# A change to a kernel

A Trainium2 kernel in Tile. Each change is traced through the code before it is run; then its result is given, and at the end why.

## The inputs

From the reference program:

~~~python
D_MODEL = 1024
BATCH = 1
SEQ = 1024
DEPTH = 1
HGRN_EXPAND = 128
HGRN_WIDTH = D_MODEL
HGRN_HEADS = HGRN_WIDTH // HGRN_EXPAND
HGRN_HEAD_V = HGRN_WIDTH // HGRN_HEADS
HGRN_CHUNK = 16
POOL_WINDOWS = (2, 4, 8, 16)
POOL_GROUPS = len(POOL_WINDOWS)
POOL_WIDTH = D_MODEL
POOL_GROUP_DIM = POOL_WIDTH // POOL_GROUPS
D_FF = 4 * D_MODEL
IN_COLS = 4 * HGRN_WIDTH + POOL_WIDTH + 2 * D_MODEL
DEEPNORM_ALPHA = (2.0 * DEPTH) ** 0.25
DEEPNORM_BETA = (8.0 * DEPTH) ** -0.25
LN_EPS = 1e-5
RMS_EPS = 1e-6
kernel_name = "hgrn2_multiscale_pool_gated_hybrid_deepnorm"
_drawn_inputs = setup_inputs
def setup_inputs(seed: int = 0) -> dict:
    key = jax.random.key(seed)
    ks = jax.random.split(key, 15)
    f32 = jnp.float32
    nrm = lambda k, s: jax.random.normal(k, s, f32)
    return {
        "x": nrm(ks[0], (BATCH, SEQ, D_MODEL)),
        "w_in": nrm(ks[1], (DEPTH, D_MODEL, IN_COLS)) * D_MODEL ** -0.5,
        "lb_logits": nrm(ks[2], (DEPTH + 1, HGRN_WIDTH)) * 0.5,
        "hgrn_norm_g": 1.0 + 0.05 * nrm(ks[3], (DEPTH, HGRN_WIDTH)),
        "w_a": nrm(ks[4], (DEPTH, HGRN_WIDTH, D_MODEL)) * HGRN_WIDTH ** -0.5,
        "w_pool": nrm(ks[5], (DEPTH, POOL_GROUPS, POOL_GROUP_DIM, POOL_GROUP_DIM)) * POOL_GROUP_DIM ** -0.5,
        "pool_scale": 1.0 + 0.05 * nrm(ks[6], (DEPTH, POOL_WIDTH)),
        "w_out": nrm(ks[7], (DEPTH, D_MODEL, D_MODEL)) * (D_MODEL ** -0.5) * DEEPNORM_BETA,
        "ln1_g": 1.0 + 0.05 * nrm(ks[8], (DEPTH, D_MODEL)),
        "ln1_b": 0.02 * nrm(ks[9], (DEPTH, D_MODEL)),
        "w_up": nrm(ks[10], (DEPTH, D_MODEL, D_FF)) * D_MODEL ** -0.5,
        "w_down": nrm(ks[11], (DEPTH, D_FF, D_MODEL)) * (D_FF ** -0.5) * DEEPNORM_BETA,
        "ln2_g": 1.0 + 0.05 * nrm(ks[12], (DEPTH, D_MODEL)),
        "ln2_b": 0.02 * nrm(ks[13], (DEPTH, D_MODEL)),
    }
def setup_inputs(seed=0):
    import zlib
    import numpy as np
    out = dict(_drawn_inputs(seed))
    spreads = {}
    factors = {'lb_logits': 6.24, 'hgrn_norm_g': 8.0, 'pool_scale': 4.593, 'ln1_b': 2.727, 'ln2_b': 2.755}
    for name, (base, spread) in spreads.items():
        noise = np.random.default_rng([zlib.crc32(name.encode()), seed]).standard_normal(out[name].shape)
        drawn = base * np.exp(spread * noise) if base else spread * noise
        out[name] = __import__('jax').numpy.asarray(drawn.astype(out[name].dtype))
    for name, factor in factors.items():
        out[name] = (out[name] * factor).astype(out[name].dtype)
    return out
~~~

## The kernel

This version passes the check below. Parts that the changes do not touch are left out, as marked.

~~~python
import math
from contextlib import ExitStack, nullcontext
import concourse.bass as bass
import concourse.tile as tile
from concourse import mybir
from concourse.masks import make_identity
from concourse._compat import with_exitstack
F32 = mybir.dt.float32
F32R = mybir.dt.float32r
U32 = mybir.dt.uint32
AF = mybir.ActivationFunctionType
ALU = mybir.AluOpType
_TC = dict(schedule_with_timeline_sim=True)
P = 128
S = 1024
D = 1024
FF = 4096
KT = D // P
HEADS = 8
HALF = 512
CH = HALF // P
SUB = 16
# ... lines 23 to 28 stand in the diff
RMS_EPS = 1e-6
QSCALE = float(P) ** -0.5
PSUM = bass.MemoryType.PSUM
# ... lines 32 to 50 left out
):
    nc = tc.nc
    V, A, G, PE = nc.vector, nc.scalar, nc.gpsimd, nc.tensor
    x2, out2 = x[0], out[0]
    w_in, w_a, w_out, w_up, w_down, w_pool = (
        t[0] for t in (w_in, w_a, w_out, w_up, w_down, w_pool)
    )
    const = ctx.enter_context(tc.tile_pool(name="const", bufs=1))
    pp = ctx.enter_context(tc.tile_pool(name="pp", bufs=4, space=PSUM))
    hd = ctx.enter_context(tc.tile_pool(name="hd", bufs=1, space=bass.MemoryType.DRAM))
    stat = ctx.enter_context(tc.tile_pool(name="stat", bufs=1))
# ... lines 62 to 70 stand in the diff
        return f"{s}_{seq[0]}"
    def act_tile():
        return act.tile([P, 2, HALF], F32R, tag="act", name=nm("act"))
    def ps_tile(tag="pj", bufs=4):
# ... lines 75 to 95 stand in the diff
            PE.matmul(ps, wh, xh, start=i == 0, stop=False)
            PE.matmul(ps, wh, xl, start=False, stop=False)
            PE.matmul(ps, wl, xh, start=False, stop=i == n - 1)
    def split_act(src):
        t = act_tile()
        hi, lo = t[:, 0], t[:, 1]
# ... lines 102 to 107 stand in the diff
    G.memset(cmask, 1.0)
    G.affine_select(
        out=cmask, in_=cmask, compare_op=ALU.is_ge, fill=0.0, base=0,
        pattern=[[1, P]], channel_multiplier=-1,
    )
    eps_rms = const.tile([P, 1], F32, name="eps_rms")
    G.memset(eps_rms, RMS_EPS)
    eps_ln = const.tile([P, 1], F32, name="eps_ln")
    G.memset(eps_ln, LN_EPS)
# ... lines 117 to 153 stand in the diff
    e01 = const.tile([P, 16], F32, name="e01")
    V.tensor_max(lb, prm[:, 0:8], prm[:, 8:16])
    V.tensor_sub(e01[:, 0:8], prm[:, 0:8], lb)
    V.tensor_sub(e01[:, 8:16], prm[:, 8:16], lb)
    A.activation(e01, e01, AF.Exp)
    V.tensor_add(lb, e01[:, 0:8], e01[:, 8:16])
# ... lines 160 to 246 stand in the diff
            T2 = T.rearrange("p (b e) -> p b e", e=2)
            p32 = small("p32", [P, CH, 4])
            p32f = p32.rearrange("p c b -> p (c b)")
            G.tensor_mul(p32f, T2[:, :, 0], T2[:, :, 1])
# ... lines 251 to 263 left out
            G.tensor_copy(ek[:, :, 1], p64[:, :, 1])
            G.tensor_mul(ek[:, :, 0], p64[:, :, 1], p32[:, :, 1])
            V.tensor_mul(q, q, fd)
            kc = tt("tD")
# ... lines 268 to 292 stand in the diff
                PE.transpose(pt[:, c * P : (c + 1) * P], ke[:, c * P : (c + 1) * P], ident)
            ket = tt("tH")
# ... lines 295 to 301 stand in the diff
                if state is None and c == 0:
                    V.tensor_copy(o, ds[:, 0:P])
                else:
                    prev = state[:, 3 * P :] if c == 0 else st[:, (c - 1) * P : c * P]
                    V.scalar_tensor_tensor(o, prev, dec[:, c : c + 1], ds[:, c * P : (c + 1) * P], ALU.mult, ALU.add)
            sc = ps_tile("hg", 2)
# ... lines 308 to 317 left out
            for c in range(CH):
                for b in (0, 2):
                    lo = c * P + b * 32
                    PE.matmul(
# ... lines 322 to 328 stand in the diff
            )
            o = ps_tile("hg", 2)
# ... lines 331 to 337 stand in the diff
            ss = small("ss", [P, CH])
            on = tt("tH")
            for c in range(CH):
                w = slice(c * P, (c + 1) * P)
# ... lines 342 to 344 left out
            for c in range(CH):
                w = slice(c * P, (c + 1) * P)
                A.activation(on[:, w], o[:, w], AF.Copy, scale=ss[:, c : c + 1])
            pt = ps_tile("tr", 2)
# ... lines 349 to 453 stand in the diff
        mv = stat.tile([P, 4], F32, tag="lmv", name=nm("lmv"), bufs=4)
        mean, rstd = mv[:, 0:1], mv[:, 2:3]
        V.bn_aggr(mv[:, 0:2], st)
        A.activation(rstd, mv[:, 1:2], AF.Sqrt, bias=eps_ln)
        if fast:
            parts = [slice(i, i + D // fast) for i in range(0, D, D // fast)]
# ... lines 460 to 466 left out
        V.tensor_scalar(mv[:, 3:4], mean, rstd, -1.0, ALU.mult, ALU.mult)
        A.activation(t, t, AF.Identity, bias=mv[:, 3:4], scale=rstd)
        V.tensor_mul(t, t, gamma)
# ... lines 470 to 541 stand in the diff
                r[t] = rows.tile([P, D], F32, tag="rows", name=nm("r"))
                st1[t] = stat_tile()
                nc.sync.dma_start(out=r[t], in_=x2[t * P : (t + 1) * P, :])
            ps = ps_tile()
# ... lines 546 to 557 left out
        for cc in range(2):
            for t in range(CH):
                mix(t, cc)
        first_tokens()
        for t in range(CH, 8):
            for cc in range(2):
# ... lines 564 to 583 stand in the diff
    def down_rows(b, out):
        rows_of = w_down[b * M * 2 * P : (b + 1) * M * 2 * P, :].rearrange("(n s p) c -> s p n c", s=2, p=P)
        def load(s, n, behind):
# ... lines 587 to 589 left out
    with tc.tile_pool(name="up", bufs=1, side="right", reuse_waits="tile") as up:
        n_c = [0]
        def c_tile():
# ... lines 593 to 599 stand in the diff
                w_load[:] = [nc.sync.dma_start(
                    out=t.rearrange("p k n c -> p k (n c)"),
                    in_=w_up[kh * HALF : (kh + 1) * HALF, i * 2 * P : (i + 1) * 2 * P].rearrange("(k p) c -> p k c", p=P),
                )]
                raw += [t[:, :, 0], t[:, :, 1]]
            return raw
        def w_part(src):
            return split(src, lambda: up.tile([P, CH, P], F32R, tag="w", name=nm("w"), bufs=12))
        def w_diff(a, b):
            t = up.tile([P, CH, P], F32, tag="t", name=nm("t"), bufs=3)
            V.tensor_sub(t, a, b)
            return t
        def copied(ps):
            t = c_tile()
            A.copy(t, ps)
            return t
        def added(a, ps):
            V.tensor_add(a, a, ps)
            return a
        def relu2(t, src):
            A.activation(t, src, AF.Relu)
# ... lines 621 to 649 stand in the diff
                nc.sync.dma_start(out=hid[i][slot], in_=t)
            s1 = c_tile()
            V.tensor_add(s1, h21, h22)
# ... lines 653 to 657 left out
            s2 = c_tile()
            V.tensor_sub(s2, s1, h11)
            put(2, s2)
            s4 = c_tile()
# ... lines 662 to 669 left out
        t1, t2 = f(act_tile()), [f(act_tile()) for _ in range(2)]
# ... lines 671 to 693 left out
        banks = [[ps_tile() for _ in range(CH)], [ps_tile(tag, 2) for tag in ("hg", "hg", "tr", "tr")]]
        ws = ws0
        def step(b, name, slot, chain, fresh):
            ops = []
            for g in range(2):
# ... lines 699 to 701 left out
                b11, b12, b21, b22 = quarters(ws, g)
# ... lines 703 to 710 left out
                src = dict(p1=b11, p2=b21, p7=t2[g], p6=t2[g], p4=t2[g], p5=t1, p3=b22)[name]
                ops.append((*parts(hh, hl, h), *parts(wh, wl, src)))
            for c in range(CH):
                ps = banks[1 - chain][c]
                w = slice(c * P, (c + 1) * P)
                for n in range(M):
                    hh, hl, wh, wl = (t[:, n % 2] for t in ops[n // 2])
                    PE.matmul(ps, hh[:, w], wh, start=fresh and n == 0, stop=False, skip_group_check=True)
                    PE.matmul(ps, hh[:, w], wl, start=False, stop=False, skip_group_check=True)
                    PE.matmul(ps, hl[:, w], wh, start=False, stop=n == M - 1, skip_group_check=True)
                yield c, ps
# ... lines 722 to 728 stand in the diff
        done = list(step(0, name, slot, chain, fresh))
        load_y(0)
        for c, ps in done:
            add_to(c, nh, ps)
    def last_norm(t):
# ... lines 734 to 744 left out
        parts = [slice(i, i + D // n) for i in range(0, D, D // n)]
# ... lines 746 to 752 left out
    dr = ctx.enter_context(tc.tile_pool(name="dr", bufs=1, side="right", reuse_waits="tile"))
    hf.append(dr.tile([P, 2, HALF], F32, tag="hf", name=nm("hf")))
    load_y(1)
    for b in range(NBLK):
        if b:
            ws = ws_nxt
        last = b == NBLK - 1
        for i, (name, slot, chain, fresh, (u, nh)) in enumerate(steps):
            if b == 0 and i == 0:
                continue
            if i == 2 and not last:
                ws_nxt = [(fw if b % 2 else dr).tile([P, M, D], F32, tag="draw", name=nm("draw"), bufs=2) for _ in range(2)]
                draws = down_rows(b + 1, ws_nxt)
# ... lines 766 to 772 stand in the diff
                if last and t == CH - 1 and name in ("p3", "p2"):
                    if name == "p3":
# ... lines 775 to 783 left out
def kernel(**inputs):
# ... lines 785 to 791 left out
    for name in _INS:
        a = _np.ascontiguousarray(inputs[name])
        arrays[f"in_{name}_dram"] = a
        args.append(nc.dram_tensor(f"in_{name}_dram", a.shape, _mybir.dt.from_np(a.dtype), kind="ExternalInput").ap())
    for i, (shape, dtype) in enumerate(_OUTS):
        dt = _mybir.dt.from_np(_np.dtype(dtype))
        args.append(nc.dram_tensor(f"out_{i}_dram", shape, dt, kind="ExternalOutput").ap())
# ... lines 799 to 803 left out
~~~

## The check

Each version is built for the chip and then run in the instruction-level simulator with its race detector on. The run must end, and the outputs must be finite and agree with the reference within bounds. A version can fail by a data race, a semaphore race, a deadlock, NaN or inf, wrong values, a read of memory that it has not written, or a refusal by the build. The simulator fills memory that was never written with NaN and refuses most reads of bytes that still belong to an earlier tile. Tile gives a tile its slot at its first write; tiles of one tag take their slots in the order in which the code first writes them, while other ready work may be reordered; a deadlock over slots is found when the kernel is built. The race detector takes semaphore waits and drains, with what follows from them, as order. Queue order serves between TensorE's matmuls and transposes, except in the row-tile case below; on another engine it does not order a compute instruction's write after an earlier compute instruction's read, whatever the distance. It also counts as data races, when nothing orders them, two engines on one PSUM bank and 32-partition quadrant, reads included; two matmuls from different row tiles of one tiling mode into one bank and quadrant; and two Pool instructions in which different Q7 cores both read or both write the same 16 partitions, the cores being counted from each operand's start partition. A wait on an engine's compute instruction covers its earlier compute instructions. Most reads of SBUF or PSUM bytes last written under another tensor's name are refused, padding included.

## Change 1, to the kernel above

~~~diff
--- before.py
+++ after.py
@@ -23,6 +23,8 @@
 NB = HALF // SUB
 HALO = 16
 LINE = 16
+NW = 12
+PRIO = 60
 WINDOWS = (2, 4, 8, 16)
 ALPHA = 2.0 ** 0.25
 LN_EPS = 1e-5
@@ -62,9 +64,7 @@
     pad = ctx.enter_context(tc.tile_pool(name="pad", bufs=1, side="right"))
     G.memset(pad.tile([P, 24], F32, name="pad_top"), 0.0)
     rows_scope, w_scope = ExitStack(), ExitStack()
-    act = ctx.enter_context(tc.tile_pool(name="act", bufs=21))
-    rows = rows_scope.enter_context(tc.tile_pool(name="rows", bufs=8, side="right"))
-    wp = w_scope.enter_context(tc.tile_pool(name="wp", bufs=3, side="right"))
+    act = ctx.enter_context(tc.tile_pool(name="act", bufs=28))
     seq = [0]
     def nm(s):
         seq[0] += 1
@@ -75,21 +75,6 @@
         return pp.tile([P, HALF], F32, tag=tag, name=nm("ps_" + tag), bufs=bufs)
     def f(t):
         return t.bitcast(F32)
-    def load_weight(src, shape, pool=None, tag="", bufs=3, urgent=True, tile_tag=None):
-        n = shape[0] * shape[1]
-        pool = pool or wp
-        with tc.high_priority() if urgent else nullcontext():
-            raw = wp.tile([P, 1024], F32, tag="raw", name=nm("raw"), bufs=2)
-            hi = pool.tile([P, 1024], F32R, tag=tile_tag or tag + "wh", name=nm("wh"), bufs=None if tile_tag else bufs)
-            lo = pool.tile([P, 1024], F32R, tag=tile_tag or tag + "wl", name=nm("wl"), bufs=None if tile_tag else bufs)
-            nc.sync.dma_start(out=raw[:, :n].rearrange("p (a b) -> p a b", b=shape[1]), in_=src)
-            A.copy(hi[:, :n], raw[:, :n])
-            V.tensor_sub(lo[:, :n], raw[:, :n], f(hi[:, :n]))
-        return tuple(t[:, :n].rearrange("p (a b) -> p a b", b=shape[1]) for t in (hi, lo))
-    def load_cols(src, c0, kt=KT, ncols=P, **kw):
-        return load_weight(src[:, c0 : c0 + ncols].rearrange("(k p) c -> p k c", p=P), (kt, ncols), **kw)
-    def load_rows(src, r0, **kw):
-        return load_weight(src[r0 : r0 + P, :].rearrange("p (k c) -> p k c", c=HALF), (2, HALF), **kw)
     def mm3(ps, terms):
         n = len(terms)
         for i, (wh, wl, xh, xl) in enumerate(terms):
@@ -102,6 +87,14 @@
         A.copy(hi, src)
         V.tensor_sub(lo, src, f(hi))
         return hi, lo
+    def split(src, tile_of):
+        hi, lo = tile_of(), tile_of()
+        A.copy(hi, src)
+        V.tensor_sub(lo, src, f(hi))
+        return hi, lo
+    def split_into(t, src):
+        A.copy(t[:, 0], src)
+        V.tensor_sub(t[:, 1], src, f(t[:, 0]))
     ident = const.tile([P, P], F32, name="ident")
     make_identity(nc, ident)
     cmask = const.tile([P, P], F32, name="cmask")
@@ -117,37 +110,119 @@
     inv_n = const.tile([P, HALO], F32, name="inv_n")
     for i in range(HALO):
         G.memset(inv_n[:, i : i + 1], 1.0 / (i + 1))
-    xh = [[None] * KT for _ in range(2)]
-    xl = [[None] * KT for _ in range(2)]
-    def split_x(u, rt, th, tl, step=CH, banks=False):
-        for k in range(KT):
-            t = act_tile()
-            th[u][k], tl[u][k] = t[:, 0], t[:, 1]
-        for c0 in range(0, CH, step):
-            w = slice(c0 * P, (c0 + step) * P)
-            for k in range(KT):
-                ps = ps_tile("hg" if k % 2 and banks else "tr", 2)
-                for c in range(c0, c0 + step):
-                    PE.transpose(ps[:, c * P : (c + 1) * P], rt[c][:, k * P : (k + 1) * P], ident)
-                A.copy(th[u][k][:, w], ps[:, w])
-                V.tensor_sub(tl[u][k][:, w], ps[:, w], f(th[u][k][:, w]))
-    rt = []
-    for t in range(8):
-        rt.append(rows.tile([P, D], F32, tag="rows", name=nm("xr")))
-        nc.sync.dma_start(out=rt[t], in_=x2[t * P : (t + 1) * P, :])
-        if t == 0:
-            early = {D: load_cols(w_in, D, urgent=False)}
-    split_x(0, rt[:CH], xh, xl, 2, True)
-    early[0] = load_cols(w_in, 0, urgent=False)
-    split_x(1, rt[CH:], xh, xl, CH, True)
-    prm_r = f(act_tile())[0:32, 0, 0:P]
-    nc.sync.dma_start(out=prm_r[0:16, :], in_=lb_logits.rearrange("l (j p) -> (l j) p", p=P))
-    nc.sync.dma_start(out=prm_r[16:24, :], in_=hgrn_norm_g[0].rearrange("(j p) -> j p", p=P))
-    nc.sync.dma_start(out=prm_r[24:32, :], in_=pool_scale[0].rearrange("(j p) -> j p", p=P))
-    prm = const.tile([P, 32], F32, name="prm")
-    ps = ps_tile("tr", 2)
-    PE.transpose(ps[:, 0:32], prm_r, ident[0:32, 0:32])
-    V.tensor_copy(prm, ps[:, 0:32])
+    r = [None] * 8
+    xp = {name: [None] * CH for name in ("a11", "a12", "a22", "s1", "s2", "s3", "s4")}
+    def transposed_parts(tiles, off, name, kp, tag):
+        ps = ps_tile(tag, 2)
+        for c in range(CH):
+            PE.transpose(ps[:, c * P : (c + 1) * P], tiles[c][:, off + kp * P : off + (kp + 1) * P], ident)
+        xp[name][kp] = act_tile()
+        split_into(xp[name][kp], ps)
+    def row_sums(t):
+        a11, a12 = r[t - CH][:, :HALF], r[t - CH][:, HALF:]
+        a21, a22 = r[t][:, :HALF], r[t][:, HALF:]
+        s1 = s1_rows[t - CH]
+        V.tensor_add(s1, a21, a22)
+        V.tensor_sub(a21, a11, a21)
+        V.tensor_sub(a11, s1, a11)
+        V.tensor_sub(a12, a12, a11)
+    def first_tokens(names=("a11", "a12")):
+        for name in names:
+            for kp in range(CH):
+                transposed_parts(r[:CH], HALF if name == "a12" else 0, name, kp, "tr")
+    def second_tokens():
+        for i, (tiles, off, name) in enumerate((
+            (r[:CH], 0, "s2"), (r[CH:], 0, "s3"), (s1_rows, 0, "s1"), (r[CH:], HALF, "a22"), (r[:CH], HALF, "s4"),
+        )):
+            with tc.high_priority(None if i == 0 else -60 * i):
+                for kp in range(CH):
+                    transposed_parts(tiles, off, name, kp, "hg" if kp % 2 and i < 2 else "tr")
+    def prod(ps, w, name, first):
+        wh, wl = w
+        for k in range(CH):
+            th, tl = xp[name][k][:, 0], xp[name][k][:, 1]
+            PE.matmul(ps, wh[:, k], th, start=first and k == 0, stop=False, skip_group_check=True)
+            PE.matmul(ps, wh[:, k], tl, start=False, stop=False, skip_group_check=True)
+            PE.matmul(ps, wl[:, k], th, start=False, stop=k == CH - 1, skip_group_check=True)
+    def w_raw(src, c1, c2):
+        raw = []
+        for kh in range(2):
+            t = wq.tile([P, CH, 2, P], F32, tag="raw", name=nm("raw"), bufs=2)
+            rows_of = src[kh * HALF : (kh + 1) * HALF, :].rearrange("(k p) c -> p k c", p=P)
+            for n, c in enumerate((c1, c2)):
+                nc.sync.dma_start(out=t[:, :, n], in_=rows_of[:, :, c : c + P])
+            raw += [t[:, :, 0], t[:, :, 1]]
+        return raw
+    def w_tile():
+        return wq.tile([P, CH, P], F32R, tag="w", name=nm("w"), bufs=NW)
+    def w_part(src):
+        return split(src, w_tile)
+    def w_diff(a, b):
+        t = wq.tile([P, CH, P], F32, tag="t", name=nm("t"), bufs=2)
+        V.tensor_sub(t, a, b)
+        return t
+    def c_tile():
+        return ca.tile([P, HALF], F32, tag="c", name=nm("c"))
+    def pair(src, c1, c2, rooms, takes, pz_tag="pj"):
+        b11, b12, b21, b22 = w_raw(src, c1, c2)
+        pa, pc, pz = ps_tile(), ps_tile(), ps_tile(pz_tag, 4 if pz_tag == "pj" else 2)
+        def copied(room, ps):
+            c = room()
+            A.copy(c, ps)
+            return c
+        def added(c, ps):
+            V.tensor_add(c, c, ps)
+            return c
+        prod(pa, w_part(b11), "a11", True)
+        c11 = copied(rooms[0], pa)
+        prod(pc, w_part(b21), "a12", True)
+        t1 = w_diff(b12, b11)
+        t2 = w_diff(b22, t1)
+        prod(pa, w_part(t2), "s2", False)
+        with tc.high_priority(PRIO):
+            takes[0](added(c11, pc))
+            c21 = copied(rooms[1], pa)
+        V.tensor_sub(t2, b21, t2)
+        prod(pz, w_part(w_diff(b22, b12)), "s3", True)
+        with tc.high_priority(PRIO):
+            c22 = copied(rooms[2], pz)
+        prod(pa, w_part(t1), "s1", False)
+        prod(pz, w_part(t2), "a22", False)
+        with tc.high_priority(PRIO):
+            takes[3](added(c22, pa))
+        prod(pa, w_part(b22), "s4", False)
+        with tc.high_priority(PRIO):
+            takes[2](added(c21, pz))
+            takes[1](pa)
+    one = const.tile([P, 1], F32, name="one")
+    G.memset(one, 1.0)
+    ca = ctx.enter_context(tc.tile_pool(name="ca", bufs=4, reuse_waits="tile"))
+    s1_rows = [c_tile() for _ in range(CH)]
+    wq = w_scope.enter_context(tc.tile_pool(name="wq", bufs=1, side="right", reuse_waits="tile"))
+    with tc.tile_pool(name="xr", bufs=8, side="right", reuse_waits="tile") as xr:
+        for t in range(8):
+            r[t] = xr.tile([P, D], F32, tag="xr", name=nm("xr"))
+        def load_x(t, i):
+            w = slice(i * HALF, (i + 1) * HALF)
+            nc.sync.dma_start(out=r[t][:, w], in_=x2[t * P : (t + 1) * P, w])
+        for i in range(2):
+            for t in range(CH):
+                load_x(t, i)
+        for t in range(CH, 8):
+            for i in range(2):
+                load_x(t, i)
+        first_tokens()
+        for t in range(CH, 8):
+            row_sums(t)
+        second_tokens()
+        prm_r = xr.tile([32, P], F32, tag="prm", name="prm_r", bufs=1)
+        nc.scalar.dma_start(out=prm_r[0:16, :], in_=lb_logits.rearrange("l (j p) -> (l j) p", p=P))
+        nc.scalar.dma_start(out=prm_r[16:24, :], in_=hgrn_norm_g[0].rearrange("(j p) -> j p", p=P))
+        nc.scalar.dma_start(out=prm_r[24:32, :], in_=pool_scale[0].rearrange("(j p) -> j p", p=P))
+        prm = const.tile([P, 32], F32, name="prm")
+        ps = ps_tile("tr", 2)
+        PE.transpose(ps[:, 0:32], prm_r, ident[0:32, 0:32])
+        V.tensor_copy(prm, ps[:, 0:32])
     g_col, pscale = prm[:, 16:24], prm[:, 24:32]
     lb = const.tile([P, 8], F32, name="lb")
     one_lb = const.tile([P, 8], F32, name="one_lb")
@@ -160,87 +235,131 @@
     V.reciprocal(lb, lb)
     V.tensor_mul(lb, lb, e01[:, 0:8])
     V.tensor_scalar(one_lb, lb, -1.0, 1.0, ALU.mult, ALU.add)
-    with tc.tile_pool(name="tmp", bufs=1, side="right") as tmp:
+    def dram(name, width=HALF):
+        return hd.tile([P, width], F32, tag=name, name=name)
+    od = [[dram(f"o{h}_{u}") for u in range(2)] for h in range(HEADS)]
+    gad = [[dram(f"ga{j}_{u}") for u in range(2)] for j in range(8)]
+    gbd = [[dram(f"gb{j}_{u}") for u in range(2)] for j in range(8)]
+    pvd = [dram(f"pv{j}", S) for j in range(8)]
+    pod = [[dram(f"po{j}_{u}") for u in range(2)] for j in range(8)]
+    with tc.tile_pool(name="tmp", bufs=1, side="right", reuse_waits="tile") as tmp:
         starts = tmp.tile([P, NB, SUB], F32, name="starts")
         G.memset(starts, 0.0)
         G.memset(starts[:, :, 0:1], 1.0)
-        att = [tmp.tile([P, CH, P], F32, name=f"att{i}") for i in range(2)]
+        att = [tmp.tile([P, CH, P], F32, name=f"att{i}") for i in range(1)]
         for t in att:
             G.memset(t, 0.0)
         def tt(tag, bufs=1):
             return tmp.tile([P, HALF], F32, tag=tag, name=nm(tag), bufs=bufs)
         def tw(tag, bufs=1):
-            width = HALF + (HALO if tag == "sig" else 2 * HALO)
-            return tmp.tile([P, width], F32, tag=tag, name=nm(tag), bufs=bufs)[:, : HALO + HALF]
+            return tmp.tile([P, HALF + 2 * HALO], F32, tag=tag, name=nm(tag), bufs=bufs)[:, : HALO + HALF]
         def small(tag, shape, bufs=2):
             n = math.prod(shape[1:])
             t = tmp.tile([P, max(n, LINE)], F32, tag=tag, name=nm(tag), bufs=bufs)[:, :n]
             return t if len(shape) == 2 else t.rearrange("p (a b) -> p a b", b=shape[2])
-        def project(c0, evac):
-            wh, wl = early[c0] if c0 in early else load_cols(w_in, c0)
-            for u in range(2):
-                ps = ps_tile()
-                n = HALF // 2 if c0 == D and u == 0 else HALF
-                for w in (slice(i, i + n) for i in range(0, HALF, n)):
-                    mm3(ps[:, w], [(wh[:, k], wl[:, k], xh[u][k][:, w], xl[u][k][:, w]) for k in range(KT)])
-                with tc.high_priority():
-                    evac(u, ps)
         def head_inputs(h):
-            fs, qs, og = [], [], []
-            def ev_f(u, ps):
-                t = tw("sig", 4)[:, :HALF]
-                A.activation(t, ps, AF.Sigmoid)
-                V.tensor_scalar(t, t, one_lb[:, h : h + 1], lb[:, h : h + 1], ALU.mult, ALU.add)
-                fs.append(t)
-            def ev_q(u, ps):
-                t = tt("q", 3)
-                A.activation(t, ps, AF.Sigmoid)
-                V.scalar_tensor_tensor(t, ps, QSCALE, t, ALU.mult, ALU.mult)
-                qs.append(t)
-            def ev_og(u, ps):
-                t = tt("og", 3)
-                A.activation(t, ps, AF.Sigmoid)
-                og.append(t)
-            project(1 * D + h * P, ev_f)
-            project(0 * D + h * P, ev_q)
-            project(3 * D + h * P, ev_og)
-            return fs, qs, og
-        def pair_values(h):
-            ws = [
-                load_weight(
-                    w_in[k4 * P : (k4 + 4) * P, 2 * D + h * P : 2 * D + (h + 2) * P].rearrange("(k p) c -> p k c", p=P),
-                    (4, 2 * P),
-                )
-                for k4 in (0, 4)
-            ]
-            vs = []
-            for u in range(2):
-                v = tmp.tile([P, CH, 2, P], F32, tag="v", name=nm("v"), bufs=3)
-                vs.append(v)
-                for c2 in range(0, CH, 2):
-                    ps = ps_tile()
-                    for c in range(2):
-                        w = slice((c2 + c) * P, (c2 + c + 1) * P)
-                        mm3(ps[:, c * 2 * P : (c + 1) * 2 * P], [
-                            (xh[u][k][:, w], xl[u][k][:, w], *(wt[:, k % 4] for wt in ws[k // 4])) for k in range(KT)
-                        ])
-                    with tc.high_priority():
-                        A.copy(v[:, c2 : c2 + 2].rearrange("p c h d -> p (c h d)"), ps)
-            return vs
+            fs, qs, og, vs = ([None, None] for _ in range(4))
+            def take_f(u):
+                def take(t):
+                    fs[u] = t
+                    A.activation(t, t, AF.Sigmoid)
+                    A.activation(t, t, AF.Identity, bias=lb[:, h : h + 1], scale=one_lb[:, h : h + 1])
+                return take
+            def take_q(u):
+                def take(src):
+                    t = qs[u] = tt("q", 3)
+                    A.activation(t, src, AF.Sigmoid)
+                    V.scalar_tensor_tensor(t, src, QSCALE, t, ALU.mult, ALU.mult)
+                return take
+            def take_og(u):
+                def take(t):
+                    og[u] = t
+                    A.activation(t, t, AF.Sigmoid)
+                return take
+            def take_v(u):
+                def take(src):
+                    if u == 0:
+                        t = c_tile()
+                        A.copy(t, src)
+                        src = t
+                    ps = ps_tile("tr", 2)
+                    for c in range(CH):
+                        PE.transpose(ps[:, c * P : (c + 1) * P], src[:, c * P : (c + 1) * P], ident)
+                    vs[u] = tmp.tile([P, CH, P], F32, tag="v", name=nm("v"), bufs=3)
+                    A.copy(vs[u].rearrange("p c d -> p (c d)"), ps)
+                return take
+            first = h == 0
+            pair(
+                w_in, D + h * P, h * P, (lambda: tt("f", 3), lambda: tt("f", 3), c_tile),
+                (take_f(0), take_q(0), take_f(1), take_q(1)), "hg" if first else "pj",
+            )
+            pair(
+                w_in, 3 * D + h * P, 2 * D + h * P, (lambda: tt("og", 3), lambda: tt("og", 3), c_tile),
+                (take_og(0), take_v(0), take_og(1), take_v(1)), "hg" if first else "pj",
+            )
+            return fs, qs, og, vs
+        def gates(j):
+            def take(dst, src=None):
+                def put(t):
+                    s = c_tile() if src else t
+                    A.activation(s, t, AF.Sigmoid)
+                    nc.sync.dma_start(out=dst, in_=s)
+                return put
+            pair(
+                w_in, 5 * D + j * P, 6 * D + j * P, (c_tile,) * 3,
+                (take(gad[j][0]), take(gbd[j][0], True), take(gad[j][1]), take(gbd[j][1])),
+            )
+        def pool_values(g):
+            def take(j, u, src=None):
+                def put(t):
+                    if src:
+                        s = c_tile()
+                        A.copy(s, t)
+                        t = s
+                    nc.sync.dma_start(out=pvd[j][:, u * HALF : (u + 1) * HALF], in_=t)
+                return put
+            j = 2 * g
+            pair(
+                w_in, 4 * D + j * P, 4 * D + (j + 1) * P, (c_tile,) * 3,
+                (take(j, 0), take(j + 1, 0, True), take(j, 1), take(j + 1, 1)),
+            )
+        def pool(j, u):
+            g = j // 2
+            win = WINDOWS[g]
+            pv = tw("pv")
+            if u == 0:
+                G.memset(pv[:, 0:HALO], 0.0)
+                nc.sync.dma_start(out=pv[:, HALO:], in_=pvd[j][:, :HALF])
+            else:
+                nc.sync.dma_start(out=pv, in_=pvd[j][:, HALF - HALO :])
+            cur = pv
+            for lev in range(g + 1):
+                s = 1 << lev
+                nx = tw("tA" if lev % 2 == 0 else "tC")
+                lo = 2 * s - 1
+                V.tensor_add(nx[:, lo:], cur[:, lo:], cur[:, lo - s : HALO + HALF - s])
+                cur = nx
+            n = HALO
+            if u == 0:
+                n += win - 1
+                V.tensor_mul(cur[:, HALO:n], cur[:, HALO:n], inv_n[:, : win - 1])
+                V.tensor_sub(pv[:, HALO:n], cur[:, HALO:n], pv[:, HALO:n])
+            V.scalar_tensor_tensor(pv[:, n:], cur[:, n:], 1.0 / win, pv[:, n:], ALU.mult, ALU.subtract)
+            nc.sync.dma_start(out=pod[j][u], in_=pv[:, HALO:])
         def blk(t):
             return t.rearrange("p (b s) -> p b s", s=SUB)
-        def pair(t):
+        def pairs_of(t):
             return t.rearrange("p (b e s) -> p b e s", e=2, s=SUB)
         def half64(t, e):
             return t.rearrange("p (c e b s) -> p c e b s", e=2, b=2, s=2 * SUB)[:, :, e]
         def bc(a, shape):
             return a.unsqueeze(len(a.shape)).to_broadcast(shape)
         def hgrn(h, u, ft, q, v, og, state):
-            fd = tt("tA")
+            fd = tw("tA")[:, :HALF]
             V.tensor_tensor_scan(fd, starts.rearrange("p b s -> p (b s)"), ft, 1.0, ALU.max, ALU.mult)
-            V.tensor_scalar(ft, ft, -1.0, 1.0, ALU.mult, ALU.add)
             k = ft
-            r = tt("tC")
+            A.activation(k, ft, AF.Identity, bias=one, scale=-1.0)
+            r = tw("tC")[:, :HALF]
             V.reciprocal(r, fd)
             T = small("T", [P, NB])
             G.tensor_copy(T, blk(fd)[:, :, SUB - 1])
@@ -268,25 +387,25 @@
             V.tensor_mul(kc, k, r)
             kr = tt("tE")
             V.tensor_mul(blk(kr), blk(kc), bc(T, [P, NB, SUB]))
-            V.tensor_copy(pair(kc)[:, :, 0], pair(kr)[:, :, 0])
+            A.copy(pairs_of(kc)[:, :, 0], pairs_of(kr)[:, :, 0])
             qc = tt("tF")
-            V.tensor_copy(pair(qc)[:, :, 1], pair(q)[:, :, 1])
+            A.copy(pairs_of(qc)[:, :, 1], pairs_of(q)[:, :, 1])
             V.tensor_mul(
-                pair(qc)[:, :, 0], pair(q)[:, :, 0],
-                bc(pair(r)[:, :, 0, SUB - 1], [P, NB // 2, SUB]),
+                pairs_of(qc)[:, :, 0], pairs_of(q)[:, :, 0],
+                bc(pairs_of(r)[:, :, 0, SUB - 1], [P, NB // 2, SUB]),
             )
-            V.tensor_mul(pair(q)[:, :, 1], pair(q)[:, :, 1], bc(T2[:, :, 0], [P, NB // 2, SUB]))
-            V.tensor_mul(pair(kr)[:, :, 0], pair(kr)[:, :, 0], bc(T2[:, :, 1], [P, NB // 2, SUB]))
+            V.tensor_mul(pairs_of(q)[:, :, 1], pairs_of(q)[:, :, 1], bc(T2[:, :, 0], [P, NB // 2, SUB]))
+            V.tensor_mul(pairs_of(kr)[:, :, 0], pairs_of(kr)[:, :, 0], bc(T2[:, :, 1], [P, NB // 2, SUB]))
             q64 = tmp.tile([P, CH, 2, 32], F32, tag="q64", name=nm("q64"))
             k64 = tmp.tile([P, CH, 2, 32], F32, tag="k64", name=nm("k64"))
-            V.tensor_copy(q64[:, :, 0], half64(q, 1)[:, :, 0])
+            A.copy(q64[:, :, 0], half64(q, 1)[:, :, 0])
             V.tensor_mul(q64[:, :, 1], half64(q, 1)[:, :, 1], bc(p32[:, :, 2], [P, CH, 32]))
-            V.tensor_copy(k64[:, :, 1], half64(kr, 0)[:, :, 1])
+            A.copy(k64[:, :, 1], half64(kr, 0)[:, :, 1])
             V.tensor_mul(k64[:, :, 0], half64(kr, 0)[:, :, 0], bc(p32[:, :, 1], [P, CH, 32]))
-            qi = tt("tA")
+            qi = tw("tA")[:, :HALF]
             b32 = lambda t: t.rearrange("p (b s) -> p b s", s=32)
             V.tensor_mul(b32(qi), b32(q), bc(eq.rearrange("p c b -> p (c b)"), [P, 16, 32]))
-            ke = tt("tC")
+            ke = tw("tC")[:, :HALF]
             V.tensor_mul(b32(ke), b32(kr), bc(ek.rearrange("p c b -> p (c b)"), [P, 16, 32]))
             pt = ps_tile("tr", 2)
             for c in range(CH):
@@ -295,7 +414,7 @@
             A.copy(ket, pt)
             ds = ps_tile("hg", 2)
             for c in range(CH):
-                PE.matmul(ds[:, c * P : (c + 1) * P], ket[:, c * P : (c + 1) * P], v[:, c, h % 2], start=True, stop=True)
+                PE.matmul(ds[:, c * P : (c + 1) * P], ket[:, c * P : (c + 1) * P], v[:, c], start=True, stop=True)
             st = tt("st", 2)
             for c in range(CH):
                 o = st[:, c * P : (c + 1) * P]
@@ -322,7 +441,7 @@
                         sc[b * 32 : b * 32 + 32, lo + 32 : lo + 64],
                         kr[:, lo : lo + 32], q[:, lo + 32 : lo + 64], start=True, stop=True,
                     )
-            at = att[(2 * h + u) % 2]
+            at = att[(2 * h + u) % 1]
             V.copy_predicated(
                 at, cmask.bitcast(U32).unsqueeze(1).to_broadcast([P, CH, P]),
                 sc.rearrange("p (c t) -> p c t", t=P),
@@ -331,7 +450,7 @@
             for c in range(CH):
                 w = slice(c * P, (c + 1) * P)
                 first = state is None and c == 0
-                PE.matmul(o[:, w], at[:, c], v[:, c, h % 2], start=True, stop=first)
+                PE.matmul(o[:, w], at[:, c], v[:, c], start=True, stop=first)
                 if not first:
                     prev = state[:, 3 * P :] if c == 0 else st[:, (c - 1) * P : c * P]
                     PE.matmul(o[:, w], qi[:, w], prev, start=False, stop=True)
@@ -349,105 +468,69 @@
             for c in range(CH):
                 PE.transpose(pt[:, c * P : (c + 1) * P], on[:, c * P : (c + 1) * P], ident)
             V.scalar_tensor_tensor(og, pt, g_col[:, h : h + 1], og, ALU.mult, ALU.mult)
-            return st, split_act(og)
-        m = [None] * 8
-        def apply_w_a(hp, parts):
-            ws = [load_rows(w_a, (hp + i) * P) for i in range(2)]
-            for j in range(8):
-                if m[j] is None:
-                    m[j] = rows.tile([P, S], F32, tag="rows", name=nm("m"))
+            nc.sync.dma_start(out=od[h][u], in_=og)
+            return st
+        nxt = head_inputs(0)
+        for h in range(HEADS):
+            fs, qs, og, vs = nxt
+            state = None
             for u in range(2):
-                for j in range(8):
-                    ps = ps_tile()
-                    mm3(ps, [
-                        (*(w[:, j // CH, j % CH * P : (j % CH + 1) * P] for w in ws[i]), *parts[hp + i][u])
-                        for i in range(2)
-                    ])
-                    mu = m[j][:, u * HALF : (u + 1) * HALF]
-                    if hp == 0:
-                        A.copy(mu, ps)
-                    else:
-                        V.tensor_add(mu, mu, ps)
-        nxt = head_inputs(0)
-        vs_nxt = pair_values(0)
-        parts = {}
-        for h in range(HEADS):
-            fs, qs, og = nxt
-            if h % 2 == 0:
-                vs = vs_nxt
-            state, parts[h] = None, []
-            for u in range(2):
-                state, hl = hgrn(h, u, fs[u], qs[u], vs[u], og[u], state)
-                parts[h].append(hl)
+                state = hgrn(h, u, fs[u], qs[u], vs[u], og[u], state)
             if h + 1 < HEADS:
                 nxt = head_inputs(h + 1)
-                if h % 2:
-                    vs_nxt = pair_values(h + 1)
-            if h >= 2 and h % 2 == 0:
-                apply_w_a(h - 2, parts)
-        def pool_inputs(g):
-            pv = [[None, None], [None, None]]
-            for i in range(2):
-                def ev_pv(u, ps):
-                    t = tw("sig", 4)
-                    if u == 0:
-                        G.memset(t[:, 0:HALO], 0.0)
-                    else:
-                        G.tensor_copy(t[:, 0:HALO], pv[i][0][:, HALF:])
-                    A.copy(t[:, HALO:], ps)
-                    pv[i][u] = t
-                project(4 * D + (2 * g + i) * P, ev_pv)
-            return pv
-        pv = pool_inputs(0)
-        apply_w_a(6, parts)
-        merged = [[None] * KT for _ in range(2)]
-        for g, win in enumerate(WINDOWS):
-            if g:
-                pv = pool_inputs(g)
-            pl = [[None, None], [None, None]]
-            for u in range(2):
+            gates(h)
+            if h % 2 == 0:
+                pool_values(h // 2)
+            else:
+                for j in (h - 1, h):
+                    for u in range(2):
+                        pool(j, u)
+    merged = [[None] * KT for _ in range(2)]
+    with tc.tile_pool(name="mg", bufs=1, side="right", reuse_waits="tile") as mg:
+        def loaded(src, tag, bufs):
+            t = c_tile() if tag == "ld" else mg.tile([P, HALF], F32, tag=tag, name=nm(tag), bufs=bufs)
+            nc.sync.dma_start(out=t, in_=src)
+            return t
+        wps = []
+        for g in range(4):
+            raw = mg.tile([P, 2, 2 * P], F32, tag="praw", name=nm("praw"), bufs=1)
+            nc.sync.dma_start(out=raw, in_=w_pool[g].rearrange("(k p) c -> p k c", p=P))
+            wps.append(split(raw, lambda: mg.tile([P, 2, 2 * P], F32R, tag="wps", name=nm("wps"), bufs=8)))
+        for u in range(2):
+            gs = []
+            for g in range(4):
+                pl = []
                 for i in range(2):
-                    cur = pv[i][u]
-                    for lev in range(g + 1):
-                        s = 1 << lev
-                        nx = tw("tA" if lev % 2 == 0 else "tC")
-                        lo = 2 * s - 1
-                        V.tensor_add(nx[:, lo:], cur[:, lo:], cur[:, lo - s : HALO + HALF - s])
-                        cur = nx
-                    pd = tt("tD")
-                    V.scalar_tensor_tensor(pd, cur[:, HALO:], 1.0 / win, pv[i][u][:, HALO:], ALU.mult, ALU.subtract)
-                    if u == 0:
-                        V.tensor_mul(pd[:, : win - 1], cur[:, HALO : HALO + win - 1], inv_n[:, : win - 1])
-                        V.tensor_sub(pd[:, : win - 1], pd[:, : win - 1], pv[i][u][:, HALO : HALO + win - 1])
-                    hl = tmp.tile([P, 2, HALF], F32R, tag="v", name=nm("pl"), bufs=3)
-                    hi, lo = hl[:, 0], hl[:, 1]
-                    A.copy(hi, pd)
-                    V.tensor_sub(lo, pd, f(hi))
-                    pl[u][i] = (hi, lo)
-            wph, wpl = load_cols(w_pool[g], 0, kt=2, ncols=256)
-            for i in range(2):
-                j = 2 * g + i
-                gb = [None, None]
-                def ev_gb(u, ps):
-                    gb[u] = tt("og", 3)
-                    A.activation(gb[u], ps, AF.Sigmoid)
-                def ev_ga(u, ps):
-                    t = tt("tE")
-                    A.activation(t, ps, AF.Sigmoid)
-                    mu = m[j][:, u * HALF : (u + 1) * HALF]
-                    V.tensor_mul(mu, mu, t)
-                project(6 * D + j * P, ev_gb)
-                project(5 * D + j * P, ev_ga)
-                for u in range(2):
+                    t = act_tile()
+                    split_into(t, loaded(pod[2 * g + i][u], "ld", 4))
+                    pl.append((t[:, 0], t[:, 1]))
+                for i in range(2):
+                    j = 2 * g + i
                     ps = ps_tile()
-                    mm3(ps, [
-                        (wph[:, c, i * P : (i + 1) * P], wpl[:, c, i * P : (i + 1) * P], *pl[u][c])
-                        for c in range(2)
-                    ])
-                    V.scalar_tensor_tensor(gb[u], ps, pscale[:, j : j + 1], gb[u], ALU.mult, ALU.mult)
-                    mu = m[j][:, u * HALF : (u + 1) * HALF]
-                    V.tensor_add(mu, mu, gb[u])
-                    merged[u][j] = split_act(mu)
+                    wh, wl = wps[g]
+                    mm3(ps, [(wh[:, c, i * P : (i + 1) * P], wl[:, c, i * P : (i + 1) * P], *pl[c]) for c in range(2)])
+                    t = loaded(gbd[j][u], "gb", 10)
+                    V.scalar_tensor_tensor(t, ps, pscale[:, j : j + 1], t, ALU.mult, ALU.mult)
+                    gs.append(t)
+            banks = [ps_tile() for _ in range(CH)] + [ps_tile(tag, 2) for tag in ("hg", "hg", "tr", "tr")]
+            for k in range(KT):
+                raw = wq.tile([P, CH, 2, P], F32, tag="raw", name=nm("raw"), bufs=2).rearrange("p k n c -> p (k n c)")
+                nc.sync.dma_start(out=raw, in_=w_a[k * P : (k + 1) * P, :])
+                ws = [split(raw[:, i * HALF : (i + 1) * HALF].rearrange("p (k c) -> p k c", c=P), w_tile) for i in range(2)]
+                t = act_tile()
+                split_into(t, loaded(od[k][u], "ld", 4))
+                for j in range(KT):
+                    wh, wl = (w[:, j % CH] for w in ws[j // CH])
+                    for i, (a, b) in enumerate(((wh, t[:, 0]), (wh, t[:, 1]), (wl, t[:, 0]))):
+                        PE.matmul(
+                            banks[j], a, b, start=k == 0 and i == 0, stop=k == KT - 1 and i == 2, skip_group_check=True
+                        )
+            for j in range(KT):
+                t = loaded(gad[j][u], "ga", 4)
+                V.tensor_mul(t, t, banks[j])
+                V.tensor_add(t, t, gs[j])
+                merged[u][j] = split_act(t)
+    rows = rows_scope.enter_context(tc.tile_pool(name="rows", bufs=8, side="right", reuse_waits="tile"))
     def stats(t, cc, st):
         V.bn_stats(st[:, cc], t[:, cc * HALF : (cc + 1) * HALF])
     def layer_norm(t, st, gamma, beta, fast=0):
@@ -470,72 +553,39 @@
         G.tensor_add(t, t, beta)
     def stat_tile():
         return stat.tile([P, 2, 6], F32, tag="lst", name=nm("lst"), bufs=8)
-    def ln_params(pool, **srcs):
+    def ln_params(tile_of, *srcs):
         out = []
-        for name, src in srcs.items():
-            out.append(pool.tile([P, D], F32, tag="ln_" + name, name="ln_" + name))
+        for src in srcs:
+            out.append(tile_of())
             nc.scalar.dma_start(out=out[-1], in_=src.to_broadcast([P, D]))
         return out
     NP = FF // P // 2
     hid = [[hd.tile([P, HALF], F32, tag=f"h{i}_{s}", name=f"h{i}_{s}") for s in range(7)] for i in range(NP)]
     xd = [hd.tile([P, D], F32, tag=f"x{t}", name=f"x{t}") for t in range(8)]
-    r = [None] * 8
-    xp = {name: [None] * CH for name in ("a11", "a12", "a22", "s1", "s2", "s3", "s4")}
-    def split(src, tile_of):
-        hi, lo = tile_of(), tile_of()
-        A.copy(hi, src)
-        V.tensor_sub(lo, src, f(hi))
-        return hi, lo
-    def split_into(t, src):
-        A.copy(t[:, 0], src)
-        V.tensor_sub(t[:, 1], src, f(t[:, 0]))
-    def transposed_parts(tiles, off, name, kp, tag):
-        ps = ps_tile(tag, 2)
-        for c in range(CH):
-            PE.transpose(ps[:, c * P : (c + 1) * P], tiles[c][:, off + kp * P : off + (kp + 1) * P], ident)
-        xp[name][kp] = act_tile() if name in ("a11", "a12", "s2", "s1") else xx_tile()
-        split_into(xp[name][kp], ps)
-    def row_sums(t):
-        a11, a12 = r[t - CH][:, :HALF], r[t - CH][:, HALF:]
-        a21, a22 = r[t][:, :HALF], r[t][:, HALF:]
-        s1 = s1_rows[t - CH]
-        V.tensor_add(s1, a21, a22)
-        V.tensor_sub(a21, a11, a21)
-        V.tensor_sub(a11, s1, a11)
-        V.tensor_sub(a12, a12, a11)
-    def first_tokens():
-        for off, name in ((0, "a11"), (HALF, "a12")):
-            for kp in range(CH):
-                transposed_parts(r[:CH], off, name, kp, "tr")
-    def second_tokens():
-        for i, (tiles, off, name) in enumerate((
-            (r[:CH], 0, "s2"), (r[CH:], 0, "s3"), (s1_rows, 0, "s1"), (r[CH:], HALF, "a22"), (r[:CH], HALF, "s4"),
-        )):
-            with tc.high_priority(None if i == 0 else -60 * i):
-                for kp in range(CH):
-                    transposed_parts(tiles, off, name, kp, "hg" if kp % 2 and i < 2 else "tr")
-    def up_prod(ps, w, name, first):
-        wh, wl = w
-        for k in range(CH):
-            th, tl = xp[name][k][:, 0], xp[name][k][:, 1]
-            PE.matmul(ps, wh[:, k], th, start=first and k == 0, stop=False, skip_group_check=True)
-            PE.matmul(ps, wh[:, k], tl, start=False, stop=False, skip_group_check=True)
-            PE.matmul(ps, wl[:, k], th, start=False, stop=k == CH - 1, skip_group_check=True)
-    ca = ctx.enter_context(tc.tile_pool(name="ca", bufs=4, reuse_waits="tile"))
-    s1_rows = [ca.tile([P, HALF], F32, tag="c", name=nm("s1")) for _ in range(CH)]
+    s1_rows[:] = [c_tile() for _ in range(CH)]
     with tc.tile_pool(name="wo", bufs=1, side="right", reuse_waits="tile") as mp:
         st1 = [None] * 8
         wo = []
         for cc in range(2):
             for k2 in range(0, KT, 2):
-                hi, lo = load_weight(
-                    w_out[k2 * P : (k2 + 2) * P, cc * HALF : (cc + 1) * HALF].rearrange("(k p) c -> p k c", p=P),
-                    (2, HALF), **({} if len(wo) < 6 else dict(pool=mp, tag="m", bufs=5)),
+                raw = wq.tile([P, CH, 2, P], F32, tag="raw", name=nm("raw"), bufs=2).rearrange("p k n c -> p (k n c)")
+                raw = raw.rearrange("p (k c) -> p k c", c=HALF)
+                nc.sync.dma_start(
+                    out=raw,
+                    in_=w_out[k2 * P : (k2 + 2) * P, cc * HALF : (cc + 1) * HALF].rearrange("(k p) c -> p k c", p=P),
                 )
                 for k in range(2):
-                    wo.append((hi[:, k], lo[:, k]))
+                    n = len(wo)
+                    if n < NW // 2:
+                        hi, lo = (w_tile().rearrange("p k c -> p (k c)") for _ in range(2))
+                    else:
+                        t = act_tile() if n < 12 else mp.tile([P, 2, HALF], F32R, tag="wo", name=nm("wo"), bufs=4)
+                        hi, lo = t[:, 0], t[:, 1]
+                    A.copy(hi, raw[:, k])
+                    V.tensor_sub(lo, raw[:, k], f(hi))
+                    wo.append((hi, lo))
             if cc == 0:
-                g1, b1 = ln_params(mp, g1=ln1_g, b1=ln1_b)
+                g1, b1 = ln_params(lambda: f(act_tile()).rearrange("p a b -> p (a b)"), ln1_g, ln1_b)
         def mix(t, cc):
             u, c = divmod(t, CH)
             if cc == 0:
@@ -564,20 +614,16 @@
                 mix(t, cc)
         begun = []
         for i in range(2):
-            src = w_up[:, i * 2 * P : i * 2 * P + P].rearrange("(k p) c -> p k c", p=P)
-            hi, lo = load_weight(src, (KT, P), pool=act, tile_tag="act")
+            raw = wq.tile([P, CH, 2, P], F32, tag="raw", name=nm("raw"), bufs=2).rearrange("p k n c -> p (k n) c")
+            nc.sync.dma_start(out=raw, in_=w_up[:, i * 2 * P : i * 2 * P + P].rearrange("(k p) c -> p k c", p=P))
+            hi, lo = split(raw, lambda: act_tile().rearrange("p a (k c) -> p (a k) c", c=P))
             ps = ps_tile(), ps_tile()
             for j, name in enumerate(("a11", "a12")):
-                up_prod(ps[j], (hi[:, j * CH : (j + 1) * CH], lo[:, j * CH : (j + 1) * CH]), name, True)
+                prod(ps[j], (hi[:, j * CH : (j + 1) * CH], lo[:, j * CH : (j + 1) * CH]), name, True)
             begun.append(ps)
-    xx = ctx.enter_context(tc.tile_pool(name="xx", bufs=7, reuse_waits="tile"))
-    n_x = [0]
-    def xx_tile():
-        n_x[0] += 1
-        return act_tile() if 7 < n_x[0] <= 12 else xx.tile([P, 2, HALF], F32R, tag="x", name=nm("x"))
     second_tokens()
+    rows_scope.close()
     w_scope.close()
-    rows_scope.close()
     fw = ctx.enter_context(tc.tile_pool(name="fw", bufs=1, side="right", reuse_waits="tile"))
     ws0 = [fw.tile([P, 4, D], F32, tag="draw", name=nm("draw"), bufs=2) for _ in range(2)]
     M = 4
@@ -593,7 +639,7 @@
             n_c[0] += 1
             return (up if n_c[0] % 2 else ca).tile([P, HALF], F32, tag="c", name=nm("c"), bufs=4)
         w_load = []
-        def w_raw(i):
+        def up_raw(i):
             raw = []
             for kh in range(2):
                 t = up.tile([P, CH, 2, P], F32, tag="raw", name=nm("raw"), bufs=2)
@@ -621,29 +667,29 @@
             A.activation(t, t, AF.Square)
             return t
         for i in range(NP):
-            b11, b12, b21, b22 = w_raw(i)
+            b11, b12, b21, b22 = up_raw(i)
             pa, pc = begun[i] if i < 2 else (ps_tile(), ps_tile())
             pz = ps_tile("hg", 2)
             if i >= 2:
-                up_prod(pa, w_part(b11), "a11", True)
+                prod(pa, w_part(b11), "a11", True)
             c11 = copied(pa)
             if i >= 2:
-                up_prod(pc, w_part(b21), "a12", True)
+                prod(pc, w_part(b21), "a12", True)
             if i == NP - 2:
                 for load in down_rows(0, ws0):
                     load(w_load[0])
             t1 = w_diff(b12, b11)
             t2 = w_diff(b22, t1)
-            up_prod(pa, w_part(t2), "s2", False)
+            prod(pa, w_part(t2), "s2", False)
             h11 = relu2(added(c11, pc), c11)
             c21 = copied(pa)
-            up_prod(pz, w_part(w_diff(b22, b12)), "s3", True)
+            prod(pz, w_part(w_diff(b22, b12)), "s3", True)
             c22 = copied(pz)
-            up_prod(pa, w_part(t1), "s1", False)
+            prod(pa, w_part(t1), "s1", False)
             V.tensor_sub(t2, b21, t2)
-            up_prod(pz, w_part(t2), "a22", False)
+            prod(pz, w_part(t2), "a22", False)
             h22 = relu2(added(c22, pa), c22)
-            up_prod(pa, w_part(b22), "s4", False)
+            prod(pa, w_part(b22), "s4", False)
             h21 = relu2(added(c21, pz), c21)
             h12 = relu2(c_tile(), pa)
             def put(slot, t):
@@ -722,7 +768,7 @@
         def load_y(u):
             for t in range(u * CH, u * CH + CH):
                 r[t] = (
-                    f(xx_tile()).rearrange("p a b -> p (a b)") if t < 7 else dr.tile([P, D], F32, tag="y7", name="y7")
+                    f(act_tile()).rearrange("p a b -> p (a b)") if t < 7 else dr.tile([P, D], F32, tag="y7", name="y7")
                 )
                 nc.gpsimd.dma_start(out=r[t], in_=xd[t])
         name, slot, chain, fresh, (u, nh) = steps[0]
@@ -766,7 +812,7 @@
             if i > 2 and not last and draws:
                 draws.pop(0)(h_load[0])
             if i == 2 and last:
-                g2, b2 = ln_params(dr, g2=ln2_g, b2=ln2_b)
+                g2, b2 = ln_params(lambda: dr.tile([P, D], F32, tag="ln", name=nm("ln"), bufs=2), ln2_g, ln2_b)
             for c, ps in step(b, name, slot, chain, fresh):
                 t = u * CH + c
                 add_to(t, nh, ps)
~~~

### Trace

1. The diff, hunk by hunk.
 - Constants: `NW = 12`, `PRIO = 60`.
 - Pools: `act` goes from 21 to 28 slots; `wp` goes, and `rows` is opened later.
 - `load_weight`, `load_cols` and `load_rows` go; `split` and `split_into` move up.
 - `row_sums` moves up, and so does `up_prod`, renamed `prod`; new outer `w_raw`, `w_part`, `w_diff` and `pair` (Winograd form), with tags `raw` 2, `w` 12, `t` 2 and `c` 4; `xr` has 8 row tiles plus `prm`.
 - `tmp`: one `att` tile, no `sig` tag, new `f`, smaller `v`; DRAM tiles `od`, `gad`, `gbd`, `pvd`, `pod`.
 - hgrn: some copies move to ScalarE, `v[:, c]` loses an index, and output goes to `od`.
 - New `mg` phase: pooling product, `w_a` over eight banks, gate merge.
 - `w_out` is loaded through `raw`, `w`, `act` and `wo`; `xx` goes and `load_y` uses `act`; renames in the up phase.

2. Is the algebra of `pair` right? `pa` holds a11·b11, then adds s2·t2, s1·t1 and s4·b22. `pc` is a12·b21; `pz` is s3·(b22-b12), then adds a22·(b21-t2). The takes give c11+pc, c21+pz, c22+pa and pa. The up phase runs the same sums. `w_raw` appends kh=0 first, so b11 and b12 come from rows 0..511 and b21 and b22 from rows 512..1023. `(take_f(0), take_q(0), take_f(1), take_q(1))` matches c11, c12, c21, c22. Values agree.

3. Do the first `act` tiles fit? `first_tokens` takes 8 and `second_tokens` takes 5×4 = 20, so 28 of 28. All are fresh and none has to wait.

4. Tag `c`: `s1_rows` holds all 4 slots. The first later `c_tile` is c22 of head 0, which needs the s1 transposes finished. Those need only `act` and `tr` slots, and both come earlier in code. No loop here.

5. Tag `w`, 12 slots. One pair makes seven splits of two tiles: b11, b21, t2, (b22-b12), t1, new t2, b22. Each is released by its own `prod`, so the seventh split takes the slots of the first. The order of first writes is fixed by the code: split 4 (the difference) comes before split 5 (`w_part(t1)`) and split 6 (`w_part(t2)`).

6. Tag `t`, from `t = wq.tile([P, CH, P], F32, tag="t", name=nm("t"), bufs=2)`. The first pair, by hand:
 - `t1 = w_diff(b12, b11)` writes tile A into slot 0.
 - `t2 = w_diff(b22, t1)` writes tile B into slot 1.
 - `prod(pa, w_part(t2), "s2", False)` reads B.
 - `V.tensor_sub(t2, b21, t2)` rewrites B in place, so B stays live.
 - `prod(pz, w_part(w_diff(b22, b12)), "s3", True)` writes a third tile, C.
 Is either slot free at C's first write? A is still to be read by `prod(pa, w_part(t1), "s1", False)`. B is still to be read by `prod(pz, w_part(t2), "a22", False)`. Three tiles are live and there are two slots.

7. Can the scheduler run those readers ahead of C? The readers of A are `A.copy(hi, src)` and `V.tensor_sub(lo, src, f(hi))` in `split`, and they write new tiles of tag `w`. Those are the ninth and tenth `w` tiles of the pair. The seventh and eighth are the split of C, and tiles of one tag are first written in code order. So the copy of A waits for the copy of C, which waits for C to be written, which waits for a slot of `t`. That slot comes only from A's or B's last reader. B's last readers write the eleventh and twelfth `w` tiles, later still. The cycle closes. Priority does not open it, because slots follow tag order; free `w` slots (6 of 12 used so far) do not help either. It occurs in the first `pair` call, for head 0, on every schedule.

8. Does a left-out line bear on this? `w_diff`, `split`, `w_tile` and `pair` are all printed whole. The up phase has the same three live differences but declares `bufs=3`, so A, B and C have a slot each; that explains why it runs.

9. Space in the head phase, in bytes. `act` 28×4096 = 114688, `ca` 8192, `wq` 8192+24576+4096 = 36864. `tmp`: starts and att 4096, f/q/og 18432, v 6144, pv/tA/tC 6528, tD/tE/tF/tH 8192, st 4096, q64/k64 2048, in all 49536. That sums to 209280. Const tiles seen add about 1440, `stat` 640 and `pad` 96, giving 211456. The limit is about 208 KiB, or about 212,800. The `small` tiles take a further 1 KiB or so, some in left-out lines, so the fit is tight and no overflow is shown by the printed lines.

10. Tags `q` and `v`, 3 slots each. u=1 is written first (takes[3]), then u=0 (takes[1]). Head h+1 comes after both `hgrn` calls of head h, so all older readers precede it. No cycle.

11. Bank use in `mg`: `banks` takes 4 pj, 2 hg and 2 tr, all eight. The earlier pj products are consumed by `V.scalar_tensor_tensor(t, ps, ...)` before the banks are written, and `gb` has 10 slots for 8 tiles. The start flag is at k == 0 and i == 0, once per bank. One PSUM input per VectorE instruction, which the Trainium skill's PSUM page allows. Sound.

12. Later `act` load: 16 merged, 6 `w_out` pieces and 2 norm rows make 24. `first_tokens` follows the first four mixes, which free 8. The peak is at most 28, so this closes.

13. The pool halo: for u=1 `pvd[j][:, HALF - HALO :]` is 1024-496 = 528 columns, which equals HALO+HALF. Both halves were stored by `pool_values`, called at even h, before `pool` at odd h. Written before read.

14. Weighing. The `t` ring is certain and is met in the first pair, while the scheduler allots slots. Space is the only rival and is not shown to overflow. The forecast is a deadlock over slots at build: `w_diff(b22, b12)` waits for a slot that only later `w` tiles can free.

Verdict before the run: it deadlocks (chance of passing: 10 in 100).

### Result

The version deadlocked.

~~~text
DeadlockException: Deadlock detected!
Tile raw_97_629 (needed by I-630, InstDMACopy from kernel.py::153) is waiting for a slot of tag 'raw' of pool 'wq' (bufs=2); all of that tag's slots are held by raw_70_482, raw_71_485.
Tile t_85_551 (needed by I-552, InstTensorTensor from kernel.py::162) is waiting for a slot of tag 't' of pool 'wq' (bufs=2); all of that tag's slots are held by t_80_525, t_81_527.
Tile eq_290_1601 (needed by I-1602, InstMemset from kernel.py::376) is waiting for a slot of tag 'eq' of pool 'tmp' (bufs=2); all of that tag's slots are held by eq_133_797, eq_157_903.
Tile ek_291_1606 (needed by I-1607, InstMemset from kernel.py::381) is waiting for a slot of tag 'ek' of pool 'tmp' (bufs=2); all of that tag's slots are held by ek_134_802, ek_158_908.
Tile tC_141_826 (needed by I-827, InstTensorTensor from kernel.py::409) is waiting for a slot of tag 'tC' of pool 'tmp' (bufs=1); all of that tag's slots are held by tC_128_787.
If the tiles on a line above must be live at the same time, raise bufs= for their tag or give some of them another tag.
  line 845, in kernel: with _tile.TileContext(nc, **_TC) as tc:
~~~

## Trying a fix

Steps 6 and 7 found it. On the line for `t_85_551`, `t_80_525` and `t_81_527` are `t1` and `t2`, and the waiting tile is `w_diff(b22, b12)`. The slot of `t_80_525` must come free first: the `t1` product moves ahead, because `bufs=3` would cost 2048 bytes that step 9's total lacks.

~~~diff
--- before.py
+++ after.py
@@ -184,8 +184,8 @@
             c21 = copied(rooms[1], pa)
         V.tensor_sub(t2, b21, t2)
+        prod(pa, w_part(t1), "s1", False)
         prod(pz, w_part(w_diff(b22, b12)), "s3", True)
         with tc.high_priority(PRIO):
             c22 = copied(rooms[2], pz)
-        prod(pa, w_part(t1), "s1", False)
         prod(pz, w_part(t2), "a22", False)
         with tc.high_priority(PRIO):
~~~

`t1` is split before the difference needs its slot, so at most two `t` tiles are live. `c21` is still copied before s1 joins `pa`, and `c22` before a22 joins `pz`, so the sums hold. The seven splits still fit 12 `w` slots, and no byte is added. The `raw`, `eq`, `ek` and `tC` waits should follow from this one. The risk is a fault hidden behind it: step 9's tight space, or a race in the new phases. Chance of passing: 82 in 100.

The patched version passed the check.

The run confirms the new order in `pair` and, with the pools unchanged, that the space fits; the patched version was not run on a chip. The patch cures the fault by order alone: the "s3" product and the `c22` copy now come behind the "s1" split. The up phase needs no mend. "must come free first" is too strong: splitting the rewritten `t2` before `w_diff(b22, b12)` would free a slot too.

## Why change 1 failed

Tiles of one tag are first written in code order, by the slot rule printed with the check. A tile therefore waits for ever when every holder of its slots can be released only through tiles of another tag that stand behind the tiles its own readers write. A tile rewritten in place keeps its slot until its last reader. The kernel before the change had no tag `t` in this phase, and its `pair` was only a rearranging helper, renamed `pairs_of` by the change; its up phase gives the same three differences `bufs=3`.

On a chip. The build stops while the instructions are being ordered, so no program exists and nothing reaches a chip.

The trace in hindsight. The forecast before the change was run was right. Steps 6 and 7 decided it, and they hold.

Step 12 is false in "the first four mixes": `for cc in range(2)` over `for t in range(CH)` makes eight `mix` calls, on four row tiles, before `first_tokens()`. It also rested on lines of `mix` that are left out.

Step 9's sum recounts to 211456 bytes against about 212,800, with the `small` tiles partly unseen. The patched version keeps these buffers, so its pass settles the space doubt. No second fault showed in the run.

To carry over. When a change adds a tag or moves code to one with fewer slots, count the tiles of that tag live at each first write, counting a tile rewritten in place until its last reader. Where they exceed `bufs`, check whether the readers that would free a slot must wait behind the new tile's own readers in another tag's order.
